# A change to a kernel

A Trainium2 kernel in raw Bass. Each change is traced through the code before it is run; then its result is given, and at the end why.

## The inputs

From the reference program:

~~~python
D_MODEL = 1024
BATCH = 1
SEQ = 512
DEPTH = 1
ROPE_THETA = 500000.0
NORM_EPS = 1e-6
BLOCK_Q = 128
MLA_HEADS = 8
MLA_NOPE_DIM = 64
MLA_ROPE_DIM = 32
MLA_QK_DIM = MLA_NOPE_DIM + MLA_ROPE_DIM
MLA_V_DIM = 64
MLA_Q_RANK = 384
MLA_KV_RANK = 256
MLA_WIDTH = MLA_HEADS * MLA_V_DIM
DIFF_HEADS = 4
DIFF_HEAD_DIM = 64
DIFF_V_DIM = 2 * DIFF_HEAD_DIM
DIFF_ROT_DIM = DIFF_HEAD_DIM // 4
DIFF_QK_WIDTH = DIFF_HEADS * 2 * DIFF_HEAD_DIM
DIFF_WIDTH = DIFF_HEADS * DIFF_V_DIM
N_BRANCHES = 2
IN_SIZES = (MLA_Q_RANK, MLA_KV_RANK, MLA_ROPE_DIM, DIFF_QK_WIDTH, DIFF_QK_WIDTH, DIFF_WIDTH, N_BRANCHES * D_MODEL)
IN_WIDTH = MLA_Q_RANK + MLA_KV_RANK + MLA_ROPE_DIM + 2 * DIFF_QK_WIDTH + DIFF_WIDTH + N_BRANCHES * D_MODEL
FFN_HIDDEN = ((-(-8 * D_MODEL // 3) + 255) // 256) * 256
CHUNK = 64
EPS = 1e-6
ATT_HEADS = 16
ATT_KV_HEADS = 2
HEAD_DIM = 64
ATT_GROUP = ATT_HEADS // ATT_KV_HEADS
ATT_WIDTH = ATT_HEADS * HEAD_DIM
KV_WIDTH = ATT_KV_HEADS * HEAD_DIM
def setup_inputs(seed=0):
    out = dict(first_inputs(seed))
    for name, value in second_inputs(seed + 1).items():
        if name != "x":
            out[name + "_2"] = value
    return out
def setup_inputs(seed=0):
    import zlib
    import numpy as np
    out = dict(_drawn_inputs(seed))
    spreads = {}
    factors = {'norm_mix_g': 3.063,
     'b_gate': 3.195,
     'mla_q_norm_g': 8.0,
     'mla_kv_norm_g': 8.0,
     'diff_lambda_k1': 8.0,
     'diff_lambda_q2': 8.0,
     'diff_subln_g': 6.647,
     'norm_ffn_g': 3.972,
     'norm_final_g': 2.842,
     'norm_g_2': 3.021,
     'b_merge_2': 24.562,
     'att_sinks_2': 64.0,
     'sg_b_2': 2.905,
     'sg_ln_g_2': 8.0,
     'sg_ln_b_2': 29.666}
    for name, (base, spread) in spreads.items():
        noise = np.random.default_rng([zlib.crc32(name.encode()), seed]).standard_normal(out[name].shape)
        drawn = base * np.exp(spread * noise) if base else spread * noise
        out[name] = __import__('jax').numpy.asarray(drawn.astype(out[name].dtype))
    for name, factor in factors.items():
        out[name] = (out[name] * factor).astype(out[name].dtype)
    return out
~~~

## The kernel

This version passes the check below. Parts that the changes do not touch are left out, as marked.

~~~python
import math
from contextlib import ExitStack
import concourse.bass as bass
from concourse import mybir
ALU = mybir.AluOpType
ACT = mybir.ActivationFunctionType
AX = mybir.AxisListType
F32 = mybir.dt.float32
F32R = mybir.dt.float32r
I32 = mybir.dt.int32
P = 128
S = 512
TT = S // P
D = 1024
KD = D // P
UNIT = 2048
EPS = 1e-6
NEG = -1e30
MH, MN, MR, MV = 8, 64, 32, 64
MQ = MN + MR
QR, KVR = 384, 256
# ... lines 22 to 31 left out
for _n, _c in ROWS:
    ROW0[_n] = sum(c for _, c in ROWS[:len(ROW0)])
NROWS = sum(c for _, c in ROWS)
NCOLS = ROW0["norm_final_g"]
COUNTS = [("lat", 4), ("dv", 2), ("qn", 2), ("qp", 1), ("kn", 2), ("mv", 1), ("dk", 2), ("dq", 2),
# ... lines 37 to 43 stand in the diff
    U0[_n] = _u
    _u += _c
NU = _u
GATE_B = [U0["gate_b"]] + [U0["merge"] + i for i in (0, 2, 4)]
MRG_D = [U0["merge"] + i for i in (1, 3, 5, 6)]
GROUPS = 2
PLAIN0 = 8 * GROUPS
DOWN_K = ((4, 2), (2, 4))
PRODUCTS = ("P1", "P6", "P2", "P7", "P5", "P4", "P3")
# ... lines 53 to 63 stand in the diff
SG_AT = AT_AT + KD
Y_AT = SG_AT + KD
def ffn_unit(n):
# ... lines 67 to 78 stand in the diff
        _per = WIDE.get(_n, 0)
        _at = _i % _per if _per else 0
# ... lines 81 to 111 left out
    def pieces(self, p, part=(0, 1)):
# ... lines 113 to 121 left out
def mla_tiles(p):
    h, ts = p // 3, MLA_TILES[p % 3]
    at = [P * sum(t + 1 for t in ts[:i]) for i in range(len(ts))]
# ... lines 125 to 139 left out
def freed(u, m):
    return dve_freed(group_of(u) + m // 2, m % 2)
def first_full(g):
    return FULL[g, 0][1]
def build(nc, A):
    with ExitStack() as ctx:
        def sem(name):
            return ctx.enter_context(nc.semaphore(name))
        def sems(names):
            return [sem(n) for n in names.split()]
# ... lines 150 to 154 left out
        stage = keep("stage", [P, 2, UNIT])
        w_hi = keep("w_hi", [P, 2, UNIT], F32R)
        w_lo = keep("w_lo", [P, 2, UNIT], F32R)
        act_hi = keep("act_hi", [P, KD, S], F32R)
        act_lo = keep("act_lo", [P, KD, S], F32R)
# ... lines 160 to 168 left out
        rope2 = keep("rope2", [P, 2, S])
        tmp = keep("tmp", [P, 2, S])
# ... lines 171 to 173 left out
        res = keep("res", [P, TT, D])
# ... lines 175 to 177 left out
        (qm, km, vm, dk, dv, om_hi, om_lo, prob, qd) = overlay(
            ("qm", [P, MH, S], F32), ("km", [P, MH, S], F32), ("vm", [P, TT, MH * MV], F32), ("dk", [P, DH, S], F32),
            ("dv", [P, TT, S], F32), ("om_hi", [P, 4, S], F32R), ("om_lo", [P, 4, S], F32R), ("prob", [P, 4, S], F32),
            ("qd", [P, 2 * DH, S], F32R))
# ... lines 182 to 186 left out
        (_, lt_hi, lt_lo, _, lat) = overlay(
            ("pad_lt", [P, 28, S], F32), ("lt_hi", [P, 5, S], F32R), ("lt_lo", [P, 5, S], F32R),
            ("pad_lat", [P, 2, S], F32), ("lat", [P, TT, LAT], F32))
        (s_hi, s_lo, sums, xacc, ssum, sl, gf_b) = overlay(
            ("s_hi", [P, 4, 7, 2 * P], F32R), ("s_lo", [P, 4, 7, 2 * P], F32R), ("sums", [P, 3, UNIT], F32),
            ("xacc", [P, 2, S], F32), ("ssum", [P, 4, 2 * P], F32), ("sl", [P, 2, S], F32), ("gf_b", [P, D], F32))
        (h_hi, h_lo) = overlay(("h_hi", [P, KF - PLAIN0, S], F32R), ("h_lo", [P, KF - PLAIN0, S], F32R))
        (n_sc,) = overlay(("n_sc", [P, TT, D], F32))
        with ExitStack() as b2:
            def b2keep(name, shape, dt=F32):
                return b2.enter_context(nc.sbuf_tensor(name, shape, dt))
# ... lines 198 to 203 stand in the diff
            q_split, k_hi, k_lo, v2_hi, prob2, pt2_hi, pt2_lo = b2share(
                ("q_split", [P, AH, S], F32R), ("k_hi", [P, AG, S], F32R), ("k_lo", [P, AG, S], F32R),
# ... lines 206 to 214 stand in the diff
            wg_t = b2keep("wg_t", [P, 8, P])
        ps_mm = ctx.enter_context(nc.psum_tensor("ps_mm", [P, 4, S], F32))
        ps_s = ctx.enter_context(nc.psum_tensor("ps_s", [P, 2, S], F32))
        ps_t = ctx.enter_context(nc.psum_tensor("ps_t", [P, S], F32))
# ... lines 219 to 224 stand in the diff
            return (ps_s[:, 0, :], ps_s[:, 1, :], ps_t[:, :], ps_o[:, :])[k % 4]
        at = [0]
# ... lines 227 to 230 left out
        ssq, var, rstd, newton = cut(16), cut(16), cut(16), cut(16)
        part = cut(32)
# ... lines 233 to 248 left out
        w_hi_made, w_lo_made, w_used = sems("w_hi_made w_lo_made w_used")
        first_bank_full, bank_free, bank_free_act = sems("first_bank_full bank_free bank_free_act")
# ... lines 251 to 259 left out
        (norm_squared, rstd_made, norm_turned, norm_hi, norm_lo) = sems(
            "norm_squared rstd_made norm_turned norm_hi norm_lo")
# ... lines 262 to 276 left out
        merged, chunk_hi_made, chunk_lo_made, silu_made, h_made = sems(
            "merged chunk_hi_made chunk_lo_made silu_made h_made")
        x_gained, down_squared, x3_made = sems("x_gained down_squared x3_made")
        (sum_landed, half_made, p1_kept, product_kept, s_summed, op_hi_made, op_made) = sems(
            "sum_landed half_made p1_kept product_kept s_summed op_hi_made op_made")
        (q2_roped, q2_hi_made, q2_lo_made, k_roped, k_hi_made, k_lo_made, v_turned, v2_wg_made, wg_turned) = sems(
            "q2_roped q2_hi_made q2_lo_made k_roped k_hi_made k_lo_made v_turned v2_wg_made wg_turned")
        (win_s_full, win_max_made, win_exp_made, win_t_full, win_pt_hi_made, win_pt_lo_made, win_pv_done, z_tanh, sink_diff,
         sink_exp, rden_made, win_p_ready, win_p_ready_act, a_gated) = sems(
            "win_s_full win_max_made win_exp_made win_t_full win_pt_hi_made win_pt_lo_made win_pv_done z_tanh sink_diff sink_exp "
            "rden_made win_p_ready win_p_ready_act a_gated")
# ... lines 288 to 293 stand in the diff
            return ap.rearrange("a (k p) n -> p (a k) n", p=P)
        w_in, w_in2 = chunks(A["w_in"]), chunks(A["w_in_2"])
        w_gate, w_up, w_down = chunks(A["w_ffn_gate"]), chunks(A["w_ffn_up"]), chunks(A["w_ffn_down"])
        uq = A["mla_w_uq"].rearrange("a (k p) (h e) -> p (a k) h e", p=P, e=MQ)
        ukv = A["mla_w_ukv"].rearrange("a (k p) (h e) -> p (a k) h e", p=P, e=MN + MV)
        wbm, wbd, wout = chunks(A["w_branch_mla"]), chunks(A["w_branch_diff"]), chunks(A["w_out"])
        wao, wso, wo2 = chunks(A["w_att_out_2"]), chunks(A["w_sg_out_2"]), chunks(A["w_o_2"])
# ... lines 301 to 308 stand in the diff
            if u in GATE_B:
                name, i = "gate_b", GATE_B.index(u)
            elif u in MRG_D:
# ... lines 312 to 314 left out
            def wide(m, c, at, ks=(4, 4), w=512):
                k0 = sum(ks[:at])
                return m[:, k0:k0 + ks[at], c:c + w], ks[at], w
            if name == "lat":
                return wide(w_in, 0, i, w=QR) if i < 2 else wide(w_in, QR, i - 2, w=LAT - QR)
            if name == "dv":
# ... lines 321 to 333 stand in the diff
            if name == "gate_m":
# ... lines 335 to 365 left out
        def _(sp):
            def load(u, s, src, k, w):
                dst = slot(stage, s, k, w)
                if len(src.shape) == 4:
                    dst = dst.rearrange("p k (h e) -> p k h e", h=src.shape[2])
                    for kk in range(k):
                        sp.dma_start(dst[:, kk], src[:, kk]).then_inc(w_landed[s], 16)
                else:
                    sp.dma_start(dst, src).then_inc(w_landed[s], 16)
            def straight(u):
                if u >= 2:
                    sp.wait_ge(w_lo_made, u - 1)
                load(u, u % 2, *unit_source(u))
            xv = A["x"].rearrange("a (t p) d -> p (a t) d", p=P)
            src0, k0, w0 = unit_source(0)
            def first_part(kk):
                sp.dma_start(slot(stage, 0, k0, w0)[:, kk, :], src0[:, kk, :]).then_inc(first_landed[kk], 16)
            half = D // 2
# ... lines 384 to 400 left out
            def spread_keys(hd):
# ... lines 402 to 408 left out
                for k in (kd_hi.bitcast(F32), kd_lo.bitcast(F32)):
                    sp.dma_start(k[DD:P, own, :], k[0:DD, own, :]).then_inc(k_spread, 16)
# ... lines 411 to 414 left out
            sp.wait_ge(od_made, DH)
            sp.wait_ge(diff_pv_done, 4 * DH)
            for t in range(TT):
                sp.dma_start(res[:, t, :], xv[:, t, :]).then_inc(res_landed, 16)
            for u in range(U0["out"], U0["ffn"]):
                straight(u)
# ... lines 421 to 427 stand in the diff
                    straight(u - 1)
                else:
                    straight(u)
            sp.dma_start(gf_b[:, :], A["norm_final_g"].rearrange("(a d) -> a d", a=1).broadcast_to([P, D])
# ... lines 432 to 438 stand in the diff
                    sp.wait_ge(win_pv_done, WIN_PIECES)
                    sp.wait_ge(a_gated, WIN_PIECES)
                    sp.dma_start(sgb_b[:, :, :].rearrange("p g i -> p (g i)"),
                                 A["sg_b_2"].rearrange("a g i -> a (g i)").broadcast_to([P, D])
# ... lines 443 to 457 stand in the diff
            def dmas(v):
                if v in PRODUCT and PRODUCT[v][1] not in BLOCK:
# ... lines 460 to 463 left out
        def _(pool):
# ... lines 465 to 481 left out
            G = nc.gpsimd
# ... lines 483 to 500 left out
            for hd in range(DH):
# ... lines 502 to 507 left out
                for step in range(3):
                    linked_after(G.tensor_tensor(t, y, y, ALU.mult))
                    linked_after(G.tensor_tensor(t, t, v, ALU.mult))
                    linked_after(G.tensor_scalar(t, t, -0.5, 1.5, ALU.mult, ALU.add))
                    if step < 2:
                        linked_after(G.tensor_tensor(y, y, t, ALU.mult))
# ... lines 514 to 537 stand in the diff
                    h, c = window_head(p % 8, 0), 2 * (p % 4)
# ... lines 539 to 548 left out
                for u, m in WIN_STREAM.banks.get(p - 1, ()):
                    n = 2 * (u - U0["zs"]) + m
# ... lines 551 to 556 stand in the diff
            act.wait_ge(ident_made, 1)
            nc.scalar.activation(fin_root[:, 5:6], ident[:, 0:1], ACT.Copy)
            def hi(u):
                s = u % 2
# ... lines 561 to 569 stand in the diff
                    act.wait_ge(w_used, u - 1)
                nc.scalar.activation(w_hi[:, s, 0:k * w], raw, ACT.Copy).then_inc(w_hi_made, 1)
            def bank(u, b):
                g, m = group_of(u) + b // 2, b % 2
                by, count = FULL[g, m]
                if by == "first":
                    act.wait_ge(first_bank_full, count)
                else:
                    act.wait_ge(w_used, count)
                return ps_mm[:, 2 * (g % 2) + m, :]
# ... lines 580 to 917 left out
            for p in range(WIN_STEPS + 1):
# ... lines 919 to 944 left out
                if 1 <= p <= NP:
# ... lines 946 to 948 left out
                    nc.scalar.activation(prob2[:, q % 4, j0:256], prob2[:, q % 4, j0:256], ACT.Copy,
                                         scale=rden2[:, c:c + 1]).then_inc(win_p_ready_act, 1)
# ... lines 951 to 965 left out
            for i in range(4):
                u = U0["vs"] + i
                hi(u + 1)
                for t in range(TT if i % 2 else 0):
                    nc.scalar.activation(vs[:, t, 512 * (i // 2):512 * (i // 2) + 512], bank(u, t), ACT.Gelu,
                                         scale=rstd[:, 4 + t:5 + t]).then_inc(gelu_made, 1)
# ... lines 972 to 990 left out
            for g in range(8):
# ... lines 992 to 994 left out
                act.wait_ge(mix_gated, g + 1)
                nc.scalar.activation(at_hi[:, g, :], tmp[:, g % 2, :], ACT.Copy).then_inc(chunk_hi_made, 1)
                sig_bank(u, m, gu, g, ROW0["b_merge_2"] + 8 + g)
            for i in range(4):
                u = U0["sgo"] + i
# ... lines 1000 to 1026 stand in the diff
            V = nc.vector
            chain = [0]
            def link(ins):
                chain[0] += 1
                ins.then_inc(dve_chain, 1)
                return chain[0]
            def after(n):
                dve.wait_ge(dve_chain, n)
            def lo(u):
                s = u % 2
# ... lines 1037 to 1043 stand in the diff
            def lo_half(u, h):
                s = u % 2
# ... lines 1046 to 1050 left out
                if h:
                    ins.then_inc(w_lo_made, 1)
            def bank(u, b):
                g, m = group_of(u) + b // 2, b % 2
                by, count = FULL[g, m]
                if by == "first":
                    dve.wait_ge(first_bank_full, count)
                else:
                    dve.wait_ge(w_used, count)
                return ps_mm[:, 2 * (g % 2) + m, :]
# ... lines 1061 to 1196 left out
                V.tensor_scalar(dv[:, t, :], bank(U0["dv"] + 1, t), rstd[:, 12 + t:13 + t], None, ALU.mult
                                ).then_inc(bank_free, 1)
# ... lines 1199 to 1236 left out
                V.tensor_copy(vm[:, t, :], bank(U0["mv"], t)).then_inc(bank_free, 1)
# ... lines 1238 to 1382 left out
            def add_residual(t, ps, n0):
                r = res[:, t, n0:n0 + 512]
                return V.tensor_tensor(r, ps, r, ALU.add)
# ... lines 1386 to 1388 left out
            for i in range(4):
# ... lines 1390 to 1394 left out
                for t in range(TT if i % 2 else 0):
                    add_residual(t, bank(u, t), 512 * (i // 2)).then_inc(bank_free, 1)
# ... lines 1397 to 1400 left out
            rsqrt(TT, 1.0 / D, made=2)
# ... lines 1402 to 1420 stand in the diff
                        V.tensor_tensor(r, half_bank(p, j), r, ALU.add).then_inc(product_kept, 1)
            def spread_p1():
                dve.wait_ge(p1_kept, 2 * GROUPS)
                dve.wait_ge(product_kept, 12 * GROUPS)
                right, left = slice(512, D), slice(0, 512)
# ... lines 1426 to 1429 left out
            def operands(j):
# ... lines 1431 to 1442 left out
                dve.wait_ge(s_summed, j + 1)
                V.tensor_tensor(s_lo[:, pr, S1:S4 + 1, :], ssum[:, :, :], s_hi[:, pr, S1:S4 + 1, :].bitcast(F32),
                                ALU.subtract).then_inc(op_made, 1)
            for j in range(KF // 2):
                ug, g = ffn_unit(2 * j), group_behind(j)
                uu = ffn_unit(2 * j + 1)
                if 0 < j <= 4 * GROUPS:
                    dve.wait_ge(op_made, j)
                for m in range(2):
                    V.tensor_tensor(sl[:, m, :], bank(ug, m), xr_b[:, :], ALU.mult).then_inc(bank_free, 1)
# ... lines 1453 to 1459 stand in the diff
                    dve.wait_ge(bank_free, freed(uu, m))
                    dve.wait_ge(silu_made, 2 * j + m + 1)
                    V.tensor_tensor(sl[:, m, :], sl[:, m, :], tmp[:, m, :], ALU.mult).then_inc(h_made, 1)
                    if j >= 4 * GROUPS:
                        c = 2 * j + m - PLAIN0
                        dve.wait_ge(chunk_hi_made, H_AT + c + 1)
                        V.tensor_tensor(h_lo[:, c, :], sl[:, m, :], h_hi[:, c, :].bitcast(F32), ALU.subtract
                                        ).then_inc(chunk_lo_made, 1)
# ... lines 1468 to 1673 left out
            for g in range(8):
# ... lines 1675 to 1678 left out
                if g >= 2:
                    dve.wait_ge(chunk_lo_made, SG_AT + g - 1)
                after(link(V.tensor_tensor(tb.rearrange("p (b n) -> p b n", b=TT),
                                           side_bank(g).rearrange("p (b n) -> p b n", b=TT),
                                           sgb_b[:, g:g + 1, :].broadcast_to([P, TT, P]), ALU.add)))
                V.tensor_tensor(tb, tb, gu[:, g, :], ALU.mult).then_inc(mix_gated, 1)
# ... lines 1685 to 1733 stand in the diff
            PASSES = ((0, 0), (0, 1), (1, 0))
# ... lines 1735 to 1740 left out
            def unit(u, s, bank_slot, due, kind, k, w, acts, a=0, b=None, chunk_waits=None, w_by_chunk=False,
# ... lines 1742 to 1754 left out
                for i, n in enumerate(order):
# ... lines 1756 to 1764 left out
                    wp, ap = PASSES[r % 3]
# ... lines 1766 to 1770 left out
                    else:
                        tt, r2 = r // (3 * k), r % (3 * k)
# ... lines 1773 to 1780 left out
            def wide_unit(u, acts, chunk_waits=None, w_by_chunk=False, token_done=None, tokens=range(TT)):
                src, k, w = unit_source(u)
                g, (at, of) = group_of(u), PLACE[u]
                k0 = sum(unit_source(u - at + i)[1] for i in range(at))
                first, last = at == 0, at == of - 1
                if not w_by_chunk:
                    pe.wait_ge(w_lo_made, u + 1)
                order = [(t, kk) for t in tokens for kk in range(k)]
                if chunk_waits is not None and first:
                    order = [(t, kk) for kk in range(k) for t in range(TT)]
                    for t in range(TT):
                        bank_due(g + t // 2, t % 2)
                seen = 0
                for t, kk in order:
                    if chunk_waits is not None and kk == seen:
                        pe.wait_ge(chunk_waits[0], chunk_waits[1] + k0 + kk + 1)
                        seen += 1
                    if first and kk == 0 and chunk_waits is None:
                        bank_due(g + t // 2, t % 2)
                    for n, (wp, ap) in enumerate(PASSES):
                        ins = T.matmul(ps_mm[:, (2 * (g % 2) + t) % 4, 0:w], acts[ap][:, k0 + kk, t * P:(t + 1) * P],
                                       slot((w_hi, w_lo)[wp], u % 2, k, w)[:, kk, :],
                                       start=(first and kk == 0 and n == 0), stop=(last and kk == k - 1 and n == 2))
                    if t == TT - 1 and kk == k - 1:
                        ins.then_inc(w_used, 1)
                    elif last and kk == k - 1:
                        ins.then_inc(first_bank_full, 1)
                    if token_done is not None and kk == k - 1:
                        token_done(t)
            acts_x = (act_hi, act_lo)
            def straight(u, kind, acts, a=0, b=None, chunk_waits=None, w_by_chunk=False):
                src, k, w = unit_source(u)
                g = group_of(u)
                unit(u, u % 2, g % 2, lambda m: bank_due(g, m), kind, k, w, acts, a, b,
                     chunk_waits=chunk_waits, w_by_chunk=w_by_chunk)
# ... lines 1816 to 2025 left out
            unit(uf, uf % 2, gf % 2, lambda m: bank_due(gf, m), "F", 8, 256, acts_x, chunk_waits=(norm_lo, KD),
                 begin_chunk=turn_rest)
            pe.wait_ge(rstd_made, 2)
            for t in range(TT):
                ins = T.transpose(ps_o[:, t * P:(t + 1) * P], rstd[:, t:t + 1].broadcast_to([P, P]), ident[:, :])
# ... lines 2031 to 2055 stand in the diff
                if u in PRODUCT:
                    product(u)
                else:
                    straight(u, "F", acts_x)
            def turn_y(n, t, ks):
                pe.wait_ge(bank_free, freed(U0["down"] + 2 * n + 1, t))
# ... lines 2062 to 2168 left out
            pe.wait_ge(vs_normed, TT)
            for g in range(8):
                if g >= 4:
                    pe.wait_ge(chunk_lo_made, SG_AT + g - 3)
# ... lines 2173 to 2175 left out
                ins.then_inc(mix_full, 1)
                straight(U0["gs"] + g // 2, "F", acts_x, 24 * (g % 2), 24 * (g % 2) + 24)
# ... lines 2178 to 2189 stand in the diff
        "w_in_2", "b_merge_2", "att_sinks_2", "sg_w_2", "sg_b_2", "sg_ln_g_2", "sg_ln_b_2", "w_att_out_2",
        "w_sg_out_2", "w_o_2", "final_g_2"]
# ... lines 2192 to 2221 left out
~~~

## The check

Each version is built for the chip and then run in the instruction-level simulator with its race detector on. The run must end, and the outputs must be finite and agree with the reference within bounds. A version can fail by a data race, a semaphore race, a deadlock, NaN or inf, wrong values, a read of memory that it has not written, or a refusal by the build. The simulator fills memory that was never written with NaN and refuses most reads of bytes that still belong to an earlier tile.

## Change 1, to the kernel above

~~~diff
--- before.py
+++ after.py
@@ -37,7 +37,7 @@
           ("gate_m", 8), ("gate_b", 1), ("merge", 7), ("out", 4),
           ("ffn", 9), ("prod0", 7), ("ffn_b", 8), ("prod1", 7), ("ffn_c", 5), ("down", 4),
           ("q2", 4), ("kv2", 1), ("za", 4), ("zs", 4), ("u2", 4), ("vs", 4), ("ga", 4), ("att", 4), ("gs", 4),
-          ("sgo", 4), ("wo", 4)]
+          ("sgo", 4), ("wo", 7)]
 U0 = {}
 _u = 0
 for _n, _c in COUNTS:
@@ -53,11 +53,22 @@
 A11, A12, A22, S1, S2, S3, S4 = range(7)
 OPERAND = {"P1": A11, "P6": S2, "P2": A12, "P7": S3, "P5": S1, "P4": A22, "P3": S4}
 BLOCK = {"P1": (0, 0), "P2": (1, 0), "P3": (1, 1)}
-SUM_SLOT = {"P6": 0, "P5": 1, "P7": 2, "P4": 0}
-SUM_LOADS = 8
-SUM_WHOLE = {"P7": 6, "P5": 6, "P6": 7, "P4": 8}
-KEPT_AT = {"P6": 0, "P2": 2, "P7": 4, "P5": 6, "P4": 8, "P3": 10}
-PRODUCT = {U0[f"prod{g}"] + i: (g, name) for g in range(GROUPS) for i, name in enumerate(PRODUCTS)}
+SUM_SLOT = {"prod0": {"P6": 0, "P5": 1, "P7": 2, "P4": 0}, "wo": {"P6": 0, "P7": 1, "P4": 0}}
+SUM_SLOT["prod1"] = SUM_SLOT["prod0"]
+SUM_LOADS = {"prod0": 0, "prod1": 8, "wo": 16}
+SUM_WHOLE = {"prod0": {"P7": 6, "P5": 6, "P6": 7, "P4": 8}, "wo": {"P7": 4, "P6": 5, "P4": 8, "P5": 8}}
+SUM_WHOLE["prod1"] = SUM_WHOLE["prod0"]
+GROUPED = ("prod0", "prod1", "wo")
+ORDER = {n: PRODUCTS if n.startswith("prod") else ("P1", "P2", "P6", "P7", "P4", "P5", "P3") for n in GROUPED}
+PRODUCT = {U0[n] + i: (n, p) for n in GROUPED for i, p in enumerate(ORDER[n])}
+STAGED = {U0["wo"] + ORDER["wo"].index("P5")}
+FIN_ORDER = (2, 3, 0, 1)
+def unit_of(n, p):
+    return U0[n] + ORDER[n].index(p)
+def made_at(n, p):
+    return 7 * GROUPED.index(n) + ORDER[n].index(p)
+def kept_at(n, p):
+    return 12 * GROUPED.index(n) + 2 * [q for q in ORDER[n] if q != "P1"].index(p)
 MERGED_AT = 0
 H_AT = MERGED_AT + KD
 AT_AT = H_AT + KF - PLAIN0
@@ -67,12 +78,12 @@
     return U0["ffn"] + n if n < 9 else U0["ffn_b"] + n - 9 if n < 17 else U0["ffn_c"] + n - 17
 def group_behind(j):
     return {4: 0, 8: 1}.get(j)
-WIDE = {"lat": 2, "mv": 1, "dv": 2, "out": 2, "down": 2, "vs": 2, "wo": 2}
+WIDE = {"lat": 2, "mv": 1, "dv": 2, "out": 2, "down": 2, "vs": 2}
 GROUP, PLACE, FULL = [], [], {}
 _g = _first = 0
 for _n, _c in COUNTS:
     for _i in range(_c):
-        if _n.startswith("prod"):
+        if _n in ORDER:
             GROUP.append(None)
             PLACE.append((0, 0))
             continue
@@ -198,6 +209,7 @@
             def b2share(*tensors):
                 with ExitStack() as sub:
                     return [sub.enter_context(nc.sbuf_tensor(n, s, d)) for n, s, d in tensors]
+            (sy_lo,) = b2share(("sy_lo", [P, 4, 4, 2 * P], F32R))
             gz = b2keep("gz", [P, KD, S])
             (wg_in,) = b2share(("pad_wg", [P, 6 * S], F32), ("wg_in", [P, 8, P], F32))[1:]
             gu = b2keep("gu", [P, KD, S])
@@ -206,9 +218,13 @@
                 ("v2_hi", [P, TT, AG, 2 * AD], F32R), ("prob2", [P, 4, S], F32), ("pt2_hi", [P, 2, S], F32R),
                 ("pt2_lo", [P, 2, S], F32R))
             (kv,) = b2share(("pad_kv", [P, 26 * S], F32), ("kv", [P, 2, S], F32))[1:]
+            (sy_hi,) = b2share(("sy_hi", [P, 4, 4, 2 * P], F32R))
             vs = b2keep("vs", [P, TT, D])
+            (p1_y,) = b2share(("p1_y", [P, 2, S], F32))
             at_hi = b2keep("at_hi", [P, KD, S], F32R)
+            (gain_y,) = b2share(("gain_y", [P, TT, D], F32))
             at_lo = b2keep("at_lo", [P, KD, S], F32R)
+            (tsum,) = b2share(("tsum", [P, 2, UNIT], F32))
             sgb_b = b2keep("sgb_b", [P, 8, P])
             lng_b = b2keep("lng_b", [P, D])
             lnb_b = b2keep("lnb_b", [P, D])
@@ -219,6 +235,17 @@
         ps_o = ctx.enter_context(nc.psum_tensor("ps_o", [P, S], F32))
         def gain(row, k):
             return gain2[:, k:k + 1] if row == "norm_g_2" else col[:, ROW0[row] + k:ROW0[row] + k + 1]
+        final_g = rope2[:, :, :].rearrange("p a n -> p (a n)")
+        def rows_of(n, p, kk, part):
+            a = OPERAND[p]
+            if n.startswith("prod"):
+                return (s_hi, s_lo)[part][:, kk, a, :]
+            if a in (A11, A12, A22):
+                half, at = {A11: (0, 0), A12: (1, 0), A22: (1, 2 * P)}[a]
+                return (act_hi, act_lo)[part][:, 2 * kk + half, at:at + 2 * P]
+            return (sy_hi, sy_lo)[part][:, kk, a - S1, :]
+        def gained(t, half):
+            return gain_y[:, t, 512 * half:512 * half + 512]
         def half_bank(name, j):
             return (ps_t, ps_o)[j][:, :] if name in ("P6", "P7", "P4") else ps_s[:, j, :]
         def side_bank(k):
@@ -288,6 +315,7 @@
         za_made, z_gated, u_gated, sig_made = sems("za_made z_gated u_gated sig_made")
         (gelu_made, vs_summed, vs_squared, vs_normed, mix_full, mix_gated) = sems(
             "gelu_made vs_summed vs_squared vs_normed mix_full mix_gated")
+        row_gained = sem("row_gained")
         (y_sum, fin_squared, pre_made, fin_rooted, fin_made, fin_made_act) = sems(
             "y_sum fin_squared pre_made fin_rooted fin_made fin_made_act")
         def chunks(ap):
@@ -301,8 +329,12 @@
         C_DQ, C_DK, C_DV = LAT, LAT + 512, LAT + 1024
         C_G = LAT + 1536
         C2 = {"q2": 0, "kv2": 1024, "za": 1280, "u2": 2304, "vs": 3328, "zs": 4352, "ga": 5376, "gs": 6400}
-        def down_block(g, half, side):
-            return w_down[:, 8 * g + half:8 * g + 8:2, 512 * side:512 * side + 512]
+        def quarter(n, half, side):
+            m, k0 = (wo2, 0) if n == "wo" else (w_down, 8 * int(n[-1]))
+            return m[:, k0 + half:k0 + 8:2, 512 * side:512 * side + 512]
+        def raw_sum(u):
+            n, p = PRODUCT[u]
+            return stage[:, u % 2, :] if u in STAGED else (tsum if n == "wo" else sums)[:, SUM_SLOT[n][p], :]
         def unit_source(u):
             name = [n for n, c in COUNTS if U0[n] <= u < U0[n] + c][0]
             i = u - U0[name]
@@ -321,13 +353,13 @@
                 return wide(w_in, C_DV, i)
             if name == "vs":
                 return wide(w_in2, C2["vs"] + 512 * (i // 2), i % 2)
-            if name in ("out", "wo"):
-                return wide({"out": wout, "wo": wo2}[name], 512 * (i // 2), i % 2)
+            if name == "out":
+                return wide(wout, 512 * (i // 2), i % 2)
             if name == "down":
                 return wide(w_down[:, PLAIN0:KF, :], 512 * (i // 2), i % 2, DOWN_K[i // 2])
             if u in PRODUCT:
-                g, p = PRODUCT[u]
-                return (down_block(g, *BLOCK[p]) if p in BLOCK else None), 4, 512
+                n, p = PRODUCT[u]
+                return (quarter(n, *BLOCK[p]) if p in BLOCK else None), 4, 512
             if name.startswith("ffn"):
                 n = [n for n in range(KF) if ffn_unit(n) == u][0]
                 return (w_gate, w_up)[n % 2][:, :, 256 * (n // 2):256 * (n // 2) + 256], 8, 256
@@ -421,7 +453,6 @@
             for n in range(KF):
                 u = ffn_unit(n)
                 if u - 7 in PRODUCT and PRODUCT[u - 7][1] == "P1":
-                    g = PRODUCT[u - 7][0]
                     straight(u - 7)
                     straight(u - 5)
                     load(u, u % 2, *unit_source(u))
@@ -432,7 +463,7 @@
                          ).then_inc(gf_landed, 16)
             for u in range(U0["down"], U0["q2"]):
                 straight(u)
-            for u in range(U0["q2"], NU):
+            for u in range(U0["q2"], U0["wo"]):
                 if u == U0["za"] + 1:
                     sp.dma_start(wg_in[:, :, :], A["sg_w_2"].rearrange("a g i j -> i (a g) j")).then_inc(wg_landed, 16)
                 if u == U0["u2"] + 2:
@@ -443,15 +474,19 @@
                                  ).then_inc(sgb_landed, 16)
                     sp.dma_start(lng_b[:, :], A["sg_ln_g_2"].broadcast_to([P, D])).then_inc(ln_landed, 16)
                     sp.dma_start(lnb_b[:, :], A["sg_ln_b_2"].broadcast_to([P, D])).then_inc(ln_landed, 16)
-                if u == U0["wo"]:
-                    sp.wait_ge(vs_normed, TT)
-                    sp.dma_start(lng_b[:, :], A["final_g_2"].rearrange("(a d) -> a d", a=1).broadcast_to([P, D])
+                if u == U0["u2"] + 2:
+                    sp.dma_start(final_g, A["final_g_2"].rearrange("(a d) -> a d", a=1).broadcast_to([P, D])
                                  ).then_inc(fg_landed, 16)
                 straight(u)
+            u = U0["wo"]
+            straight(u)
+            straight(u + 1)
+            sp.wait_ge(w_lo_made, u + 1)
+            load(u + 6, u % 2, *unit_source(u + 6))
             ov = A["out"].rearrange("a (t p) d -> p (a t) d", p=P)
-            for t in range(TT):
-                sp.wait_ge(fin_made, t + 1)
-                sp.wait_ge(fin_made_act, t + 1)
+            for pos, t in enumerate(FIN_ORDER):
+                sp.wait_ge(fin_made, pos + 1)
+                sp.wait_ge(fin_made_act, pos + 1)
                 sp.dma_start(ov[:, t, :], res[:, t, :]).then_inc(out_written, 16)
             sp.wait_ge(out_written, 16 * TT)
         def landed_count(u):
@@ -514,24 +549,25 @@
                     else:
                         G.tensor_tensor(y, y, t, ALU.mult).then_inc(diff_rstd_made, 1)
                         pool.wait_ge(diff_rstd_made, hd + 1)
-            def block_into(i, g, half, side, add=False):
-                out = sums[:, i, :].rearrange("p (k n) -> p k n", k=4)
-                (pool.dma_start(out, down_block(g, half, side), accum_op=ALU.add) if add else
-                 pool.dma_start(out, down_block(g, half, side))).then_inc(sum_landed, 16)
+            def block_into(out, signal, n, half, side, add=False):
+                out = out.rearrange("p (k n) -> p k n", k=4)
+                (pool.dma_start(out, quarter(n, half, side), accum_op=ALU.add) if add else
+                 pool.dma_start(out, quarter(n, half, side))).then_inc(signal, 16)
             for g in range(GROUPS):
-                pool.wait_ge(w_lo_made, ffn_unit(1) + 1 if g == 0 else U0[f"prod{g - 1}"] + PRODUCTS.index("P4") + 1)
-                block_into(2, g, 0, 1)
-                block_into(0, g, 0, 1)
-                block_into(1, g, 0, 0)
-                pool.wait_ge(sum_landed, 16 * (SUM_LOADS * g + 3))
-                block_into(2, g, 1, 1, add=True)
-                block_into(0, g, 1, 1, add=True)
-                block_into(1, g, 0, 1, add=True)
-                pool.wait_ge(sum_landed, 16 * (SUM_LOADS * g + 6))
-                block_into(0, g, 0, 0, add=True)
-                pool.wait_ge(w_lo_made, U0[f"prod{g}"] + PRODUCTS.index("P6") + 1)
-                pool.wait_ge(sum_landed, 16 * (SUM_LOADS * g + 7))
-                block_into(0, g, 1, 0, add=True)
+                n = f"prod{g}"
+                pool.wait_ge(w_lo_made, ffn_unit(1) + 1 if g == 0 else unit_of("prod0", "P4") + 1)
+                block_into(sums[:, 2, :], sum_landed, n, 0, 1)
+                block_into(sums[:, 0, :], sum_landed, n, 0, 1)
+                block_into(sums[:, 1, :], sum_landed, n, 0, 0)
+                pool.wait_ge(sum_landed, 16 * (SUM_LOADS[n] + 3))
+                block_into(sums[:, 2, :], sum_landed, n, 1, 1, add=True)
+                block_into(sums[:, 0, :], sum_landed, n, 1, 1, add=True)
+                block_into(sums[:, 1, :], sum_landed, n, 0, 1, add=True)
+                pool.wait_ge(sum_landed, 16 * (SUM_LOADS[n] + 6))
+                block_into(sums[:, 0, :], sum_landed, n, 0, 0, add=True)
+                pool.wait_ge(w_lo_made, unit_of(n, "P6") + 1)
+                pool.wait_ge(sum_landed, 16 * (SUM_LOADS[n] + 7))
+                block_into(sums[:, 0, :], sum_landed, n, 1, 0, add=True)
             pool.wait_ge(consts_landed, 80)
             for p in range(WIN_STEPS + 2):
                 if p < WIN_PIECES:
@@ -551,6 +587,28 @@
                     pool.wait_ge(z_tanh, n + 1)
                     linked_after(G.tensor_scalar(tmp[:, m, :], tmp[:, m, :], 1.0, None, ALU.add))
                     G.tensor_tensor(gu[:, n, :], tmp[:, m, :], gu[:, n, :], ALU.mult).then_inc(z_gated, 1)
+            n, loads = "wo", SUM_LOADS["wo"]
+            u5 = unit_of(n, "P5")
+            pool.wait_ge(mix_gated, 8)
+            for i in range(2):
+                block_into(tsum[:, i, :], sum_landed, n, 0, 1)
+            pool.wait_ge(sum_landed, 16 * (loads + 2))
+            for i in range(2):
+                block_into(tsum[:, i, :], sum_landed, n, 1, 1, add=True)
+            pool.wait_ge(sum_landed, 16 * (loads + 4))
+            block_into(tsum[:, 0, :], sum_landed, n, 0, 0, add=True)
+            pool.wait_ge(w_lo_made, unit_of(n, "P2") + 1)
+            block_into(stage[:, u5 % 2, :], sum_landed, n, 0, 0)
+            pool.wait_ge(sum_landed, 16 * (loads + 6))
+            block_into(stage[:, u5 % 2, :], sum_landed, n, 0, 1, add=True)
+            pool.wait_ge(w_lo_made, unit_of(n, "P6") + 1)
+            block_into(tsum[:, 0, :], sum_landed, n, 1, 0, add=True)
+            pool.wait_ge(fg_landed, 16)
+            for p, half, tiles in (("P2", 0, (0, 1)), ("P4", 0, (2, 3)), ("P5", 1, (2, 3))):
+                for j, t in enumerate(tiles):
+                    cc = slice(512 * half, 512 * half + 512)
+                    pool.wait_ge(product_kept, kept_at(n, p) + j + 1)
+                    G.tensor_tensor(gained(t, half), res[:, t, cc], final_g[:, cc], ALU.mult).then_inc(row_gained, 1)
         @block.scalar
         def _(act):
             act.dma_start(rows[0:ROWS[0][1], :], row_source(ROWS[0][0])).then_inc(first_row_landed, 16)
@@ -561,9 +619,9 @@
                 src, k, w = unit_source(u)
                 raw = stage[:, s, 0:k * w]
                 if u in PRODUCT and src is None:
-                    g, p = PRODUCT[u]
-                    raw = sums[:, SUM_SLOT[p], :]
-                    act.wait_ge(sum_landed, 16 * (SUM_LOADS * g + SUM_WHOLE[p]))
+                    n, p = PRODUCT[u]
+                    raw = raw_sum(u)
+                    act.wait_ge(sum_landed, 16 * (SUM_LOADS[n] + SUM_WHOLE[n][p]))
                 else:
                     act.wait_ge(w_landed[s], landed_count(u))
                 if u >= 2:
@@ -1000,27 +1058,42 @@
                 hi(u + 1)
                 for m in range(2):
                     c = 2 * i + m
+                    if c == KD - 1:
+                        hi(U0["wo"] + 1)
                     act.wait_ge(y_sum, c + 1)
                     nc.scalar.activation(act_hi[:, c, :], gu[:, c, :], ACT.Copy).then_inc(chunk_hi_made, 1)
+                act.wait_ge(s_summed, 4 * GROUPS + i + 1)
+                nc.scalar.activation(sy_hi[:, i, :, :].rearrange("p a n -> p (a n)"),
+                                     tmp[:, :, :].rearrange("p a n -> p (a n)"), ACT.Copy
+                                     ).then_inc(op_hi_made, 1)
             def fin_squares(i, t):
-                act.wait_ge(bank_free, freed(U0["wo"] + 2 * i + 1, t))
+                pos = (0, 1, 2, 3)[t] if i == 0 else FIN_ORDER.index(t)
+                p = ("P2", "P4")[t // 2] if i == 0 else ("P3", "P5")[t // 2]
+                act.wait_ge(product_kept, kept_at("wo", p) + t % 2 + 1)
                 part_squares(i, t, 0, res, tmp[:, t % 2, :], fin_squared)
-                act.wait_ge(fin_squared, 4 * i + t + 1)
+                act.wait_ge(fin_squared, 4 * i + pos + 1)
             nc.scalar.activation(fin_root[:, 4:5], halfpi, ACT.Sqrt)
-            hi(U0["wo"] + 1)
-            hi(U0["wo"] + 2)
-            for t in range(3):
+            u = U0["wo"]
+            for j in range(2):
+                act.wait_ge(half_made, made_at("wo", "P1") + 1) if j == 0 else act.wait_ge(w_used, u + 1)
+                nc.scalar.activation(p1_y[:, j, :], half_bank("P1", j), ACT.Copy).then_inc(p1_kept, 1)
+            hi(u + 2)
+            hi(u + 3)
+            for t in range(2):
                 fin_squares(0, t)
-            hi(U0["wo"] + 3)
-            fin_squares(0, 3)
-            for t in range(TT):
+            hi(u + 4)
+            hi(u + 5)
+            for t in range(2, 4):
+                fin_squares(0, t)
+            hi(u + 6)
+            for pos, t in enumerate(FIN_ORDER):
                 fin_squares(1, t)
                 act.wait_ge(pre_made, 1)
                 nc.scalar.activation(fin_root[:, t:t + 1], part[:, 4 + t:5 + t], ACT.Sqrt, scale=1.0 / D,
                                      bias=var[:, t:t + 1]).then_inc(fin_rooted, 1)
-                act.wait_ge(x_gained, 12 + t + 1)
-                act.wait_ge(rstd_made, 4 + t)
-                nc.scalar.activation(res[:, t, 0:D // 2], vs[:, t, 0:D // 2], ACT.Copy, scale=rstd[:, t:t + 1]
+                act.wait_ge(row_gained, t + 1)
+                act.wait_ge(rstd_made, 4 + pos)
+                nc.scalar.activation(res[:, t, 0:D // 2], gained(t, 0), ACT.Copy, scale=rstd[:, t:t + 1]
                                      ).then_inc(fin_made_act, 1)
         @block.vector
         def _(dve):
@@ -1037,7 +1110,7 @@
                 src, k, w = unit_source(u)
                 raw = stage[:, s, 0:k * w]
                 if u in PRODUCT and src is None:
-                    raw = sums[:, SUM_SLOT[PRODUCT[u][1]], :]
+                    raw = raw_sum(u)
                 dve.wait_ge(w_hi_made, u + 1)
                 V.tensor_tensor(w_lo[:, s, 0:k * w], raw, w_hi[:, s, 0:k * w].bitcast(F32), ALU.subtract
                                 ).then_inc(w_lo_made, 1)
@@ -1402,19 +1475,19 @@
             lo(uf + 1)
             dve.wait_ge(xr_turned, 2)
             after(link(V.tensor_copy(xr_b[:, :], ps_o[:, :])))
-            def keep_product(g, p):
-                u = U0[f"prod{g}"] + PRODUCTS.index(p)
+            def keep_product(n, p):
+                u, g = unit_of(n, p), GROUPED.index(n)
                 for j in range(2):
-                    dve.wait_ge(half_made, 7 * g + PRODUCTS.index(p) + 1) if j == 0 else dve.wait_ge(w_used, u + 1)
+                    dve.wait_ge(half_made, made_at(n, p) + 1) if j == 0 else dve.wait_ge(w_used, u + 1)
                     if p == "P1":
-                        if g:
+                        if n == "prod1":
                             V.tensor_tensor(xacc[:, j, :], half_bank(p, j), xacc[:, j, :], ALU.add).then_inc(p1_kept, 1)
                         continue
                     t = j + (2 if p in ("P7", "P5", "P4") else 0)
                     n0 = 0 if p in ("P2", "P4") else 512
                     r = res[:, t, n0:n0 + 512]
                     if p in ("P5", "P3"):
-                        dve.wait_ge(product_kept, 12 * g + KEPT_AT[{"P5": "P7", "P3": "P6"}[p]] + j + 1)
+                        dve.wait_ge(product_kept, kept_at(n, {"P5": "P7", "P3": "P6"}[p]) + j + 1)
                     if p in ("P6", "P7"):
                         V.tensor_tensor(r, r, half_bank(p, j), ALU.subtract).then_inc(product_kept, 1)
                     else:
@@ -1453,7 +1526,7 @@
                 lo(ug + 2)
                 if g is not None:
                     for i, p in enumerate(PRODUCTS):
-                        keep_product(g, p)
+                        keep_product(f"prod{g}", p)
                         lo(ug + i + 3)
                 for m in range(2):
                     V.tensor_tensor(tmp[:, m, :], bank(uu, m), xr_b[:, :], ALU.mult).then_inc(bank_free, 1)
@@ -1685,49 +1758,85 @@
                 dve.wait_ge(chunk_hi_made, SG_AT + g + 1)
                 V.tensor_tensor(at_lo[:, g, :], tb, at_hi[:, g, :].bitcast(F32), ALU.subtract).then_inc(chunk_lo_made, 1)
                 normed(gu[:, g, :], U0["gs"] + g // 2, g % 2)
+            def chunk_lo(c):
+                dve.wait_ge(chunk_hi_made, Y_AT + c + 1)
+                V.tensor_tensor(act_lo[:, c, :], gu[:, c, :], act_hi[:, c, :].bitcast(F32), ALU.subtract
+                                ).then_inc(chunk_lo_made, 1)
+            def sums_lo(i):
+                dve.wait_ge(op_hi_made, 12 * GROUPS + i + 1)
+                V.tensor_tensor(sy_lo[:, i, :, :].rearrange("p a n -> p (a n)"), tmp[:, :, :].rearrange("p a n -> p (a n)"),
+                                sy_hi[:, i, :, :].bitcast(F32).rearrange("p a n -> p (a n)"), ALU.subtract
+                                ).then_inc(op_made, 1)
+            def row_sums(i):
+                even, odd, a, b = gu[:, 2 * i, :], gu[:, 2 * i + 1, :], slice(0, 2 * P), slice(2 * P, S)
+                dve.wait_ge(y_sum, 2 * i + 2)
+                if i:
+                    dve.wait_ge(op_made, 4 * GROUPS + i)
+                link(V.tensor_tensor(tmp[:, 1, a], even[:, a], even[:, b], ALU.subtract))
+                after(link(V.tensor_tensor(tmp[:, 0, a], even[:, b], odd[:, b], ALU.subtract)))
+                after(link(V.tensor_tensor(tmp[:, 0, b], tmp[:, 0, a], even[:, a], ALU.subtract)))
+                V.tensor_tensor(tmp[:, 1, b], odd[:, a], tmp[:, 0, b], ALU.add).then_inc(s_summed, 1)
             for i in range(4):
                 u = U0["sgo"] + i
                 lo(u + 1)
+                if i:
+                    sums_lo(i - 1)
                 for m in range(2):
                     c = 2 * i + m
                     dve.wait_ge(sig_made, KD + c + 1)
                     V.tensor_tensor(gu[:, c, :], bank(u, m), gu[:, c, :], ALU.mult).then_inc(bank_free, 1)
                     dve.wait_ge(bank_free, freed(u, m))
                     V.tensor_tensor(gu[:, c, :], gu[:, c, :], gz[:, c, :], ALU.add).then_inc(y_sum, 1)
-                    dve.wait_ge(chunk_hi_made, Y_AT + c + 1)
-                    V.tensor_tensor(act_lo[:, c, :], gu[:, c, :], act_hi[:, c, :].bitcast(F32), ALU.subtract
-                                    ).then_inc(chunk_lo_made, 1)
+                    if c < KD - 1:
+                        chunk_lo(c)
+                row_sums(i)
+            lo(U0["wo"] + 1)
+            chunk_lo(KD - 1)
+            sums_lo(3)
             def fin_norm(t):
                 v, y, n = var[:, 4 + t:5 + t], rstd[:, t:t + 1], newton[:, t:t + 1]
-                dve.wait_ge(fin_squared, 4 + t + 1)
+                pos = FIN_ORDER.index(t)
+                dve.wait_ge(fin_squared, 4 + pos + 1)
                 link(V.scalar_tensor_tensor(out=v, in0=part[:, 4 + t:5 + t], scalar=1.0 / D, in1=var[:, t:t + 1],
                                             op0=ALU.mult, op1=ALU.add))
-                dve.wait_ge(fin_rooted, t + 1)
+                dve.wait_ge(fin_rooted, pos + 1)
                 after(link(V.reciprocal(y, fin_root[:, t:t + 1])))
                 after(link(V.tensor_tensor(n, y, y, ALU.mult)))
                 after(link(V.scalar_tensor_tensor(out=n, in0=n, scalar=-0.5, in1=v, op0=ALU.mult, op1=ALU.mult)))
                 V.scalar_tensor_tensor(out=y, in0=n, scalar=1.5, in1=y, op0=ALU.add, op1=ALU.mult
                                        ).then_inc(rstd_made, 1)
-                dve.wait_ge(rstd_made, 4 + t)
-                dve.wait_ge(x_gained, 12 + t + 1)
-                V.tensor_scalar(res[:, t, D // 2:D], vs[:, t, D // 2:D], y, None, ALU.mult).then_inc(fin_made, 1)
-            for i in range(4):
-                u = U0["wo"] + i
-                if u + 1 < NU:
-                    lo(u + 1)
-                if i == 0:
-                    dve.wait_ge(fg_landed, 16)
-                if i == 3:
-                    dve.wait_ge(fin_squared, TT)
-                    V.tensor_scalar(var[:, 0:4], part[:, 0:4], 1.0 / D, EPS, ALU.mult, ALU.add).then_inc(pre_made, 1)
-                    dve.wait_ge(pre_made, 1)
-                for t in range(TT if i % 2 else 0):
-                    cc = slice(512 * (i // 2), 512 * (i // 2) + 512)
-                    add_residual(t, bank(u, t), 512 * (i // 2)).then_inc(bank_free, 1)
-                    dve.wait_ge(bank_free, freed(u, t))
-                    V.tensor_tensor(vs[:, t, cc], res[:, t, cc], lng_b[:, cc], ALU.mult).then_inc(x_gained, 1)
-                    if i == 3:
-                        fin_norm(t)
+                dve.wait_ge(rstd_made, 4 + pos)
+                dve.wait_ge(row_gained, t + 3) if t >= 2 else dve.wait_ge(x_gained, 8 + t + 1)
+                V.tensor_scalar(res[:, t, D // 2:D], gained(t, 1), y, None, ALU.mult).then_inc(fin_made, 1)
+            def spread(tt, cc, op):
+                link(V.tensor_tensor(res[:, tt, cc], res[:, tt, cc], p1_y[:, :, :], op))
+                after(chain[0])
+            u, right, left, up, down = U0["wo"], slice(512, D), slice(0, 512), slice(0, 2), slice(2, 4)
+            lo(u + 2)
+            keep_product("wo", "P2")
+            lo(u + 3)
+            keep_product("wo", "P6")
+            dve.wait_ge(p1_kept, 2 * GROUPS + 2)
+            spread(down, left, ALU.add)
+            lo(u + 4)
+            keep_product("wo", "P7")
+            dve.wait_ge(product_kept, kept_at("wo", "P7") + 2)
+            spread(down, right, ALU.subtract)
+            lo(u + 5)
+            keep_product("wo", "P4")
+            spread(up, right, ALU.subtract)
+            lo(u + 6)
+            keep_product("wo", "P5")
+            dve.wait_ge(fin_squared, TT)
+            V.tensor_scalar(var[:, 0:4], part[:, 0:4], 1.0 / D, EPS, ALU.mult, ALU.add).then_inc(pre_made, 1)
+            dve.wait_ge(pre_made, 1)
+            fin_norm(2)
+            fin_norm(3)
+            keep_product("wo", "P3")
+            for t in range(2):
+                dve.wait_ge(product_kept, kept_at("wo", "P3") + t + 1)
+                V.tensor_tensor(gained(t, 1), res[:, t, right], final_g[:, right], ALU.mult).then_inc(x_gained, 1)
+                fin_norm(t)
         @block.tensor
         def _(pe):
             T = nc.tensor
@@ -2031,25 +2140,25 @@
             ins.then_inc(xr_turned, 1)
             unit(uf + 1, (uf + 1) % 2, (gf + 1) % 2, lambda m: bank_due(gf + 1, m), "F", 8, 256, acts_x)
             def product(u):
-                g, p = PRODUCT[u]
-                i = PRODUCTS.index(p)
+                n, p = PRODUCT[u]
                 pe.wait_ge(w_lo_made, u + 1)
-                if p == "P1":
-                    pe.wait_ge(op_made, 4 * (g + 1))
                 for j in range(2):
                     if p == "P2":
-                        pe.wait_ge(p1_kept, 2 * g + j + 1)
+                        pe.wait_ge(p1_kept, 2 * GROUPED.index(n) + j + 1)
                     elif p in ("P7", "P5", "P4", "P3"):
-                        before = {"P7": "P6", "P5": "P2", "P4": "P7", "P3": "P5"}[p]
-                        pe.wait_ge(product_kept, 12 * g + KEPT_AT[before] + j + 1)
-                    elif g:
-                        pe.wait_ge(product_kept, 12 * (g - 1) + KEPT_AT["P3" if p == "P1" else "P4"] + j + 1)
+                        pe.wait_ge(product_kept, kept_at(n, {"P7": "P6", "P5": "P2", "P4": "P7", "P3": "P5"}[p]) + j + 1)
+                    elif n == "prod1":
+                        pe.wait_ge(product_kept, kept_at("prod0", "P3" if p == "P1" else "P4") + j + 1)
                     opens = p in ("P1", "P6", "P5")
                     for kk in range(4):
-                        for n, (wp, ap) in enumerate(PASSES):
-                            ins = T.matmul(half_bank(p, j), (s_hi, s_lo)[ap][:, kk, OPERAND[p], j * P:(j + 1) * P],
+                        if n == "wo" and p in ("P1", "P2"):
+                            pe.wait_ge(chunk_lo_made, Y_AT + 2 * kk + (1 if p == "P1" else 2))
+                        else:
+                            pe.wait_ge(op_made, 4 * GROUPED.index(n) + kk + 1)
+                        for i, (wp, ap) in enumerate(PASSES):
+                            ins = T.matmul(half_bank(p, j), rows_of(n, p, kk, ap)[:, j * P:(j + 1) * P],
                                            slot((w_hi, w_lo)[wp], u % 2, 4, 512)[:, kk, :],
-                                           start=(opens and kk == 0 and n == 0), stop=(kk == 3 and n == 2),
+                                           start=(opens and kk == 0 and i == 0), stop=(kk == 3 and i == 2),
                                            skip_group_check=True)
                     ins.then_inc(half_made, 1) if j == 0 else ins.then_inc(w_used, 1)
             for u in range(uf + 2, U0["down"]):
@@ -2178,12 +2287,8 @@
             pe.wait_ge(chunk_lo_made, SG_AT + 8)
             for i in range(4):
                 straight(U0["sgo"] + i, "F", (at_hi, at_lo))
-            for i in range(2):
-                pe.wait_ge(chunk_lo_made, Y_AT + 4 * (i + 1))
-                wide_unit(U0["wo"] + i, acts_x)
-            for tokens in ((0, 1), (2,), (3,)):
-                for i in (2, 3):
-                    wide_unit(U0["wo"] + i, acts_x, tokens=tokens)
+            for u in range(U0["wo"], NU):
+                product(u)
 _INS = ["x", "positions", "norm_mix_g", "w_in", "b_gate", "mla_q_norm_g", "mla_w_uq", "mla_kv_norm_g", "mla_w_ukv",
         "diff_lambda_q1", "diff_lambda_k1", "diff_lambda_q2", "diff_lambda_k2", "diff_subln_g", "w_branch_mla",
         "w_branch_diff", "w_out", "norm_ffn_g", "w_ffn_gate", "w_ffn_up", "w_ffn_down", "norm_final_g", "norm_g_2",
~~~

### Trace

1. Hunks in order.
 - Counts: `wo` goes from 4 to 7 units.
 - Tables: `SUM_SLOT`, `SUM_LOADS`, `SUM_WHOLE` gain `wo`; `made_at` and `kept_at` are new.
 - `WIDE` and group loop: `wo` has no bank group.
 - SBUF overlays: `sy_lo`, `sy_hi`, `p1_y`, `gain_y`, `tsum`; `final_g` is a view of `rope2`.
 - Helpers `rows_of`, `gained`, `quarter`, `raw_sum`; semaphore `row_gained`.
 - SP: early `final_g` load, loads for P1, P2 and P3, outputs in `FIN_ORDER`.
 - Pool: `block_into` takes a destination; eight `wo` sum DMAs on `sum_landed`; six gain products.
 - ACT: `sy_hi`, `p1_y`, the new `hi` order, the final norm.
 - DVE: `row_sums`, `sums_lo`, `keep_product("wo", ...)`, `spread`, `fin_norm`.
 - PE: `product` for `wo` over `ps_s`, `ps_t`, `ps_o`.

2. Algebra. `row_sums` forms S3 = A11-A21, S1 = A21-A22, S2 = S1-A11, S4 = A12+S2, in the flat order S1, S2, S3, S4 of `tmp`, which `a - S1` indexes. The weight sums are P7: B12+B22; P6: that plus B11; P4: that plus B21; P5: B11+B12. The required results are C11 = P1+P2, C12 = P5+P3-P6-P1, C21 = P1+P6+P7+P4 and C22 = P5-P1-P6-P7. `ps_s` holds P1 then P1+P2, reopens for P5, then holds P5+P3; `ps_t`/`ps_o` hold P6, P6+P7, P6+P7+P4. The signs in `keep_product` and the three `spread` calls give exactly these. Values are right.

3. Counts. `kept_at("wo", ...)` gives P2 24, P6 26, P7 28, P4 30, P5 32, P3 34, the order of the DVE calls. `made_at("wo","P1")` is 14, so ACT waits for 15. `p1_kept` stands at 4 before `wo`; PE waits for 5 and 6, which ACT's two copies give. `x_gained` was waited at 12+t+1 with four increments from the left half, so 8+t+1 fits now. `row_gained` gives 1..4 for the left tiles in order, 5 and 6 for right tiles 2 and 3, matching `t + 1` and `t + 3`. These close.

4. Overlays. `sy_lo` is 4·4·256·4 = 16 KiB, the size of `gz`. `sums_lo(i - 1)` writes the bytes of `gz` chunks 2i-2 and 2i-1, already read before `row_sums(i-1)`, whose start waits `y_sum`. `sy_hi` covers `vs`, last read for the mix, before the sgo results that lead to `s_summed`. `p1_y` and `gain_y` cover `at_hi` and `at_lo`, whose sgo matmuls precede P1 on PE; MATMULs complete in program order. `tsum` is 16 KiB over `sgb_b`, `lng_b`, `lnb_b`, `wg_t`, 4 KiB each; `pool.wait_ge(mix_gated, 8)` follows the last mix. No space is added. `final_g` over `rope2` is loaded after `win_pv_done` is complete; the rope lines are left out.

5. `tmp` reuse. The first `row_sums` follows the waits on `chunk_hi_made` for the last mix chunk. Trips 1 to 3 wait `op_made` at 8+i, which follows ACT's read through `op_hi_made`. Inside, `after(link(...))` orders each dependent write. Closed.

6. Stage slots. P5 uses slot (u+5)%2, P2's slot; Pool waits `w_lo_made, unit_of(n, "P2") + 1`, so P2's raw bytes are used up. P3 goes to P1's slot after `w_lo_made, u + 1` with SP's u equal to U0+1, which is past P1. `landed_count` is partly left out.

7. Deadlock. `hi(wo+1)` before `y_sum` 8 needs `w_used` at `wo`, meaning sgo's last unit done, which does not need that sum. `hi(u+5)` needs P7 done, which needs P6 kept, placed on DVE before `lo(u+4)`. P4's sum needs Pool's eighth load, gated by P6's `lo`. No cycle is found.

8. The sum DMAs, with base 16·16 = 256. Loads 1 and 2 go to `tsum` 0 and 1; Pool waits 288. Loads 3 and 4 add; Pool waits 320. Load 5 is `block_into(tsum[:, 0, :], sum_landed, n, 0, 0, add=True)`. Then Pool waits only `w_lo_made` for P2 and issues load 6, `block_into(stage[:, u5 % 2, :], sum_landed, n, 0, 0)`, on the same semaphore. Is load 5 known to have landed when load 6 is issued?

9. P2's `w_lo` comes from `hi(u+1)` and `lo(u+1)`, which read the stage slot SP filled. Neither depends on `sum_landed`. The next Pool wait is `16 * (loads + 6)`, after load 6 is in flight. So loads 5 and 6 may be in flight together.

10. Who waits between them? `SUM_WHOLE["wo"]["P6"]` is 5, so ACT's `hi(u + 2)` does `act.wait_ge(sum_landed, 336)` and then reads `tsum[:, 0, :]`. From 320, sixteen increments are needed, and thirty-two may be arriving from two DMAs. The Trainium skill's DMA page says each of the engines posts its own +1, that the engines finish independently, and that with two DMAs in flight on one semaphore a wait for the first can pass before it has fully landed. Both DMAs being on Pool's queue does not order them.

11. Could ACT's wait be settled before load 6 is issued? `hi(u + 2)` stands after the two `p1_y` copies, which wait for P1's matmuls, while load 6 waits only for P2's `lo`. Nothing makes Pool wait for ACT there. So the wait at 336 can be met by increments of load 6.

12. The sibling values. P7 waits 4, and load 5 follows Pool's wait for 4, so that is exact. P4 and P5 wait 8, all loads. In the `prod` groups P7 and P5 wait 6 behind Pool's wait for 6, and P6 waits 7 while load 8 follows Pool's `SUM_LOADS[n] + 7` wait. Only the `wo` value 5 lacks such a wait. A consequence would be a read of `tsum[:, 0, :]` beside load 5's accumulate.

13. Weighing: the algebra, counts, overlays and deadlock checks close. The one open fault is the shared count on `sum_landed` between loads 5 and 6, a wait that different increments can meet; the unordered `tsum` read is its consequence. The order is unguarded on every run, though its harm depends on timing, and a detector should report the semaphore first. The forecast is a semaphore race.

Verdict before the run: it fails with a semaphore race (chance of passing: 22 in 100).

### Result

The version failed with a semaphore race.

~~~text
SemaphoreRace: Pool (I-753) increments semaphore 207:sum_landed from 336 to 352 and is not ordered after Activation (I-2486)'s wait for it >= 336, which can be met by Pool (I-751) (incremented it to 336) and also by this update: on hardware the wait may pass after either.
~~~

## Trying a fix

Steps 8 to 12 found this. Pool I-751 is load 5, taking `sum_landed` (207) from 320 to 336; I-753 is load 6, from 336 to 352; Activation I-2486 is P6's wait for 336. Pool must wait for `loads + 5` before load 6; no other printed `sum_landed` wait has this gap.

~~~diff
--- before.py
+++ after.py
@@ -599,4 +599,5 @@
             block_into(tsum[:, 0, :], sum_landed, n, 0, 0, add=True)
             pool.wait_ge(w_lo_made, unit_of(n, "P2") + 1)
+            pool.wait_ge(sum_landed, 16 * (loads + 5))
             block_into(stage[:, u5 % 2, :], sum_landed, n, 0, 0)
             pool.wait_ge(sum_landed, 16 * (loads + 6))
~~~

Load 6's increments now come after Pool's wait for 336, so after every increment that P6's wait counts, and load 5 has landed by then. Counts and space stay as they were. Load 5 depends on nothing behind the new wait, so no cycle arises. Loads 7 and 8 may overlap, but P4 and P5 wait for all eight. The remaining risk is a second fault, likely in `landed_count` or other left-out lines. Chance of passing: 84 in 100.

The patched version passed the check.

The run confirms that one wait, `16 * (loads + 5)`, clears the report and that no second fault shows in the simulator; the patched version was not run on a chip. It cures the fault, since load 5 has landed before load 6 is issued, and gives up the overlap of those two loads. Letting `"P6"` wait for 6 in `SUM_WHOLE["wo"]` would be another place; no run tested it.

## Why change 1 failed

For a wait for at least a count, an uncounted increment is safe when it is ordered after the wait or after the increments that the wait counted. The message reports that load 6's increment is not ordered after the wait and can itself meet it, and the Trainium skill's DMA page gives the mechanism. Before the change, `sum_landed` served only the `prod` groups, where Pool's own waits for 6 and 7 stand before loads 7 and 8, while `wo` used plain loads. By that page, a chip could read a partly accumulated `tsum`.

The trace in hindsight. The forecast was right. Steps 8 to 11 decided it: 256 as base, 320 after load 4, 336 awaited by ACT, and load 6 issued behind `w_lo_made` alone.

One detail of step 6 is false: SP's `u` there is `U0["wo"]`, not U0+1, so `sp.wait_ge(w_lo_made, u + 1)` waits for P1's own `w_lo`; that still frees P1's slot, so the step's conclusion stands. Step 12's "Only the `wo` value 5 lacks such a wait" holds for what ACT waits on: 4 and 8 in `wo`, 6, 7 and 8 in `prod`.

Steps 4 and 6 rested partly on left-out lines (the rope uses, `landed_count`). The patched version keeps those overlays and the algebra and passes, which settles these doubts for the simulator only.

To carry over. When DMAs share one counting semaphore, check for every waited value whether the next DMA on it is issued only after that value was reached, and if not, whether its increments can meet the wait; a wait on another semaphore does not give that order unless it is itself ordered after that value.
